# A change to a kernel

A Trainium2 kernel in Tile. Each change is traced through the code before it is run; then its result is given, and at the end why.

## The inputs

From the reference program:

~~~python
D_MODEL = 1024
BATCH = 1
SEQ = 512
DEPTH = 1
GRID_W = 64
CTX_LEN = 256
MIX_W = D_MODEL
NA_HEADS = 8
NA_HEAD_DIM = 64
NA_W = NA_HEADS * NA_HEAD_DIM
NA_KH = 8
NA_KW = 16
SGU_GROUPS = 8
SGU_W = MIX_W - NA_W
SGU_GROUP_DIM = SGU_W // SGU_GROUPS
SGU_CHUNK = 128
IN_COLS = 3 * NA_W + 2 * SGU_W
N_GROUPS = 4
EXPERTS_PER_GROUP = 4
N_EXPERTS = N_GROUPS * EXPERTS_PER_GROUP
TOP_K = 2
D_EXPERT = D_MODEL // 2
N_MOD = 6
EPS = 1e-6
DEPTH_2 = 2
D_MIX = D_MODEL
D_CONV = D_MIX // 4
D_LRU = D_MIX // 4
D_ATTN = D_MIX // 2
CONV_KERNEL = 31
LRU_HEADS = 4
LRU_HEAD_DIM = D_LRU // LRU_HEADS
LRU_CONV = 4
LRU_C = 8.0
HEAD_DIM = 64
N_Q_HEADS = D_ATTN // HEAD_DIM
N_KV_HEADS = 2
GQA_REP = N_Q_HEADS // N_KV_HEADS
KV_DIM = N_KV_HEADS * HEAD_DIM
WINDOW = 128
BLOCK = 128
REL_BUCKETS = 32
REL_MAX_DIST = 128
D_FF = 2816
ALPHA = (2.0 * DEPTH_2) ** 0.25
BETA = (8.0 * DEPTH_2) ** -0.25
LN_EPS = 1e-5
D_IN = 2 * D_CONV + 2 * D_LRU + D_ATTN + 2 * KV_DIM
def setup_inputs(seed=0):
    out = dict(first_inputs(seed))
    for name, value in second_inputs(seed + 1).items():
        if name != "x":
            out[name + "_2"] = value
    return out
def setup_inputs(seed=0):
    import zlib
    import numpy as np
    out = dict(_drawn_inputs(seed))
    spreads = {}
    factors = {'q_gain': 8.0,
     'k_gain': 8.0,
     'rpb': 8.0,
     'sgu_ln': 200.0,
     'sgu_b': 200.0,
     'out_gain': 16.587,
     'rg_b': 200.0,
     're_b': 200.0,
     'conv_dw_b_2': 8.0,
     'conv_ln_g_2': 3.138,
     'conv_ln_b_2': 8.0,
     'lru_conv_b_2': 3.857,
     'lru_ba_2': 64.0,
     'lru_bx_2': 31.638,
     'attn_sinks_2': 23.436,
     'rg_w': 2.889,
     're_w': 3.533,
     'w1': 2.746,
     'rel_bias_2': 2.782}
    for name, (base, spread) in spreads.items():
        noise = np.random.default_rng([zlib.crc32(name.encode()), seed]).standard_normal(out[name].shape)
        drawn = base * np.exp(spread * noise) if base else spread * noise
        out[name] = __import__('jax').numpy.asarray(drawn.astype(out[name].dtype))
    for name, factor in factors.items():
        out[name] = (out[name] * factor).astype(out[name].dtype)
    return out
~~~

## The kernel

This version passes the check below. Parts that the changes do not touch are left out, as marked.

~~~python
from contextlib import ExitStack, contextmanager
import numpy as np
import concourse.bass as bass
from concourse import mybir
F32 = mybir.dt.float32
F32R = mybir.dt.float32r
I32 = mybir.dt.int32
AF = mybir.ActivationFunctionType
OP = mybir.AluOpType
AX = mybir.AxisListType
P = 128
D = 1024
S = 512
KD = D // P
ND = 512
# ... lines 16 to 25 left out
HALVES = (slice(0, 256), slice(256, 512))
SETS = {"natural_log_exp_and_others": (AF.Exp, AF.Ln),
        "gelu_apprx_tanh_and_others": (AF.Gelu_apprx_tanh, AF.Tanh), "silu_and_others": (AF.Silu, AF.Tanh)}
AHEAD = 210
WAIT = mybir.DependencyInfo(mybir.DependencyClass.Sync, mybir.DependencyReason.DATA)
# ... lines 31 to 37 stand in the diff
C_J = 668
C_DUM = 676
C_BASE = 678
C_SEG = 696
C_W = 776
# ... lines 43 to 47 left out
class Weights(list):
# ... lines 49 to 52 left out
class Pieces:
    def __init__(self, c, src):
        self.c, self.src = c, src
# ... lines 56 to 59 left out
class Core:
    def __init__(self, tc, stack, a):
        self.tc, self.nc, self.a = tc, tc.nc, a
        pool = lambda name, bufs, **k: stack.enter_context(tc.tile_pool(name=name, bufs=bufs, reuse_waits="tile", **k))
        self.cst = pool("cst", 1)
        self.keep = pool("keep", 1)
        self.rawp = pool("raw", 2)
        self.spl = pool("spl", 4)
        self.tmp = pool("tmp", 9)
        self.xs = pool("xs", 4)
        self.psum = None
        self.dram = pool("dram", 1, space=bass.MemoryType.DRAM)
        nc = self.nc
        self.cs = self.cst.tile([P, KD, 2], F32, name="cs")
        nc.scalar.dma_start(self.cs, a["cc"])
        self.k = self.cst.tile([P, C_W], F32, name="consts")
        nc.scalar.dma_start(self.k, a["consts"])
        self.ident = self.k[:, C_ID:C_ID + P]
        self.ones = self.k[:, C_ONE:C_ONE + P]
        self.eps6 = self.cst.tile([P, 1], F32, name="eps6")
        nc.vector.memset(self.eps6, 1e-6)
        self.eps5 = self.cst.tile([P, 1], F32, name="eps5")
        nc.vector.memset(self.eps5, 1e-5)
        self.vecs = self.cst.tile([P, a["vecs"].shape[1]], F32, name="vecs")
        nc.scalar.dma_start(self.vecs, a["vecs"])
        self.v2 = self.cst.tile([P, V_W], F32, name="vecs2")
        nc.scalar.dma_start(self.v2, a["vecs2"])
        self.tiny = self.cst.tile([P, 1], F32, name="tiny")
        nc.vector.memset(self.tiny, 1e-18)
        self.few, self.loads = 0, []
        self.more_raws()
        self.ahead = AHEAD
        self.forget_table()
    @contextmanager
    def banks(self, **tags):
        with self.tc.tile_pool(name="psum", bufs=1, space=bass.MemoryType.PSUM, reuse_waits="tile") as pool:
# ... lines 96 to 98 left out
    def ps(self, name):
        pool, tags = self.psum
        tag = name if name in tags else "any"
        return pool.tile([P, 512], F32, name=name, tag=tag, bufs=tags[tag])
    def t(self, name="t", dtype=F32, shape=(P, 512)):
        return self.tmp.tile(list(shape), dtype, name=name, tag="t")
# ... lines 105 to 115 left out
            r = pool.tile([P, 2048], F32, name="raw", tag=tag)
# ... lines 117 to 127 left out
    def chunk(self, src, n=2048, room=None):
        with self.tc.high_priority(offset=self.ahead):
            r = self.load(src, n) if src.space == bass.MemoryType.DRAM else src
            w = Weights()
            for o in range(0, n, PIECE):
                m = min(PIECE, n - o)
                if room is None:
                    h = self.spl.tile([P, PIECE], F32R, name="wh", tag="wh")
                    l = self.spl.tile([P, PIECE], F32R, name="wl", tag="wl")
                else:
                    h, l = room(o)
                self.split(h[:, :m], l[:, :m], r[:, o:o + m])
                w.append((h, l))
        return w
    def first_chunks(self, src, early):
        w = Weights()
        def step(j):
            h = self.spl.tile([P, PIECE], F32R, name="wh", tag="wh")
            l = self.spl.tile([P, PIECE], F32R, name="wl", tag="wl")
            self.split(h, l, r[j // 2][:, j % 2 * PIECE:(j % 2 + 1) * PIECE])
            w.append((h, l))
        with self.tc.high_priority(offset=self.ahead):
            r = [self.load(src[j], 2048) for j in range(2)]
            for j in range(early):
                step(j)
        return w, [lambda j=j: step(j) for j in range(early, 4)]
    def split(self, h, l, x):
        self.nc.scalar.copy(h, x)
        self.nc.vector.tensor_sub(l, x, h.bitcast(F32))
    def mm3(self, ps, ah, al, bh, bl, first, last):
        mm = self.nc.tensor.matmul
        if bl is None:
            mm(ps, al.bitcast(F32), bh, start=first, stop=False)
            mm(ps, ah.bitcast(F32), bh, start=False, stop=last)
            return
        mm(ps, al, bh, start=first, stop=False)
        mm(ps, ah, bl, start=False, stop=False)
        mm(ps, ah, bh, start=False, stop=last)
    def rstd(self, out, ssq, n, eps):
        nc = self.nc
        w = out.free_size()
        if w > 64:
            y, q = self.t("rs0")[:, :w], self.t("rs1")[:, :w]
        else:
            small = self.cst.tile([P, 2, w], F32, name="rss", tag="rss%d" % w, bufs=2)
            y, q = small[:, 0], small[:, 1]
        self.act(y, ssq, AF.Ln, bias=self.eps6 if eps == 1e-6 else self.eps5, scale=1.0 / n)
        self.act(y, y, AF.Exp, scale=-0.5)
        nc.vector.tensor_mul(q, y, y)
        nc.vector.scalar_tensor_tensor(q, ssq, n * eps, q, op0=OP.add, op1=OP.mult)
        nc.vector.tensor_scalar(q, q, -0.5 / n, 1.5, op0=OP.mult, op1=OP.add)
        nc.vector.tensor_mul(out, y, q)
# ... lines 180 to 186 left out
    def act(self, out, x, func, **more):
# ... lines 188 to 190 left out
        self.users.append(i)
    def queue(self, later, earlier):
        if earlier is not None:
            self.tc.add_manual_dep(later.ins, earlier.ins.name, QUEUED)
    def forget_table(self):
        self.tab, self.loaded, self.users = None, None, []
    def new_xs(self, name):
# ... lines 198 to 227 stand in the diff
    for k in range(KD):
        sq = c.t("sq")
        nc.scalar.square(sq[:, :n], x[:, k])
        nc.tensor.matmul(ps[:, :n], c.ones, sq[:, :n], start=k == 0, stop=k == KD - 1)
    rs = c.t("rs")
    c.rstd(rs[:, :n], ps[:, :n], D, 1e-6)
    for k in range(KD):
        nc.vector.tensor_mul(x[:, k], x[:, k], rs[:, :n])
def modulate(c, x, n, cols, cond, hi, lo):
    nc = c.nc
    for k in range(KD):
        sc, sh = cols[:, 0, k, cond:cond + 1], cols[:, 1, k, cond:cond + 1]
        h = c.t("h")[:, :n]
        nc.scalar.activation(hi(k), x[:, k], AF.Identity, bias=sh, scale=sc)
        nc.vector.tensor_scalar(h, x[:, k], sc, sh, op0=OP.mult, op1=OP.add)
        nc.vector.tensor_sub(lo(k), h, hi(k).bitcast(F32))
def head_norm(c, ps, ms, n, gain):
    rs = c.t("hrs")
    c.rstd(rs[:, :n], ms[:, :n], 64, 1e-6)
# ... lines 247 to 253 stand in the diff
        phase.enter_context(c.banks(any=8))
        cs = c.cs
        with tc.high_priority():
            for half in range(2):
                xload = nc.sync.dma_start(x[:, half * 4:half * 4 + 4], a["xT"][:, half * 4:half * 4 + 4])
        c.act(cs, cs, AF.Silu)
        nc.vector.memset(cst, 0.0)
        nc.vector.tensor_copy(cst[:, :, 0:2], cs)
        cols = c.cst.tile([P, 2, KD, 2], F32, name="cols")
        pc = c.ps("cols")
        hh, hl = c.new_xs("hh"), c.new_xs("hl")
        rms_in(c, x, S)
        with tc.tile_pool(name="early", bufs=6, reuse_waits="tile") as early, tc.issue_after(xload.ins):
            c.more_raws((early, "raw", 6), own_first=True)
# ... lines 268 to 275 stand in the diff
            ready = nc.vector.tensor_scalar_add(cols[:, 0], cols[:, 0], 1.0)
            xc = c.rawp.tile([P, KD, CTX], F32, name="xc", tag="raw")
            nc.sync.dma_start(xc, a["ctxT"])
            c.more_raws()
        R = st.enter_context(tc.tile_pool(name="attn", bufs=1, reuse_waits="tile"))
        R2 = st.enter_context(tc.tile_pool(name="attn2", bufs=4, reuse_waits="tile"))
        R3 = st.enter_context(tc.tile_pool(name="attn3", bufs=3, reuse_waits="tile"))
# ... lines 283 to 291 left out
        qh = [RQ.tile([P, 4, P], F32R, name="qh", tag="q") for _ in range(4)]
        ql = [RQ.tile([P, 4, P], F32R, name="ql", tag="q") for _ in range(4)]
        late = []
        def heads(w, xh, xl, n, gain, done):
            ps = [c.ps("ph") for _ in range(2)]
            for k in range(KD):
# ... lines 298 to 300 left out
            sq = [c.t("hsq") for _ in range(2)]
            for mm in range(2):
                nc.scalar.square(sq[mm][:, :n], ps[mm][:, :n])
            late.append((ps, sq, n, gain, done))
        def finish():
            if late:
                ps, sq, n, gain, done = late.pop()
                ms = [c.ps("hms") for _ in range(2)]
                for mm in range(2):
                    nc.tensor.matmul(ms[mm][:, :n], c.k[:, C_BLK:C_BLK + P], sq[mm][:, :n], start=True, stop=True)
                for mm in range(2):
                    done(mm, head_norm(c, ps[mm], ms[mm], n, gain)[:, :n])
        def put_q(m, v):
            c.split(qh[m].rearrange("p t (r c) -> p t r c", r=8), ql[m].rearrange("p t (r c) -> p t r c", r=8),
                    v.rearrange("p (r t c) -> p t r c", r=8, t=4))
        hch = R3.tile([P, KD, CTX], F32R, name="hch", tag="b8")
        hcl = R3.tile([P, KD, CTX], F32R, name="hcl", tag="b8")
        for half in range(2):
            w = c.chunk(a["w_q"][half])
            heads(w, lambda k: at(hh, k), lambda k: at(hl, k), S, qg, lambda mm, v, half=half: put_q(2 * half + mm, v))
            if half == 0:
# ... lines 322 to 324 left out
        for half in range(2):
            w = c.chunk(a["w_k"][half])
            heads(w, lambda k: at(hh, k), lambda k: at(hl, k), S, kg,
                  lambda mm, v, half=half: c.split(kh[:, 2 * half + mm], kl[:, 2 * half + mm], v))
            heads(w, lambda k: hch[:, k], lambda k: hcl[:, k], CTX, kg,
                  lambda mm, v, half=half: c.split(kch[:, 2 * half + mm], kcl[:, 2 * half + mm], v))
        def tokens(w, sh, sl):
            ps = c.ps("tok")
            for k in range(KD):
# ... lines 334 to 337 left out
        w = [c.chunk(a["w_v"][half]) for half in range(2)]
        for i in range(4):
            v = c.t("v")
            nc.scalar.copy(v, own(w, i))
            finish()
            nc.gpsimd.dma_start(v_dram[i * P:(i + 1) * P, :], v)
        vc = R.tile([P, 2, ND], F32, name="vc")
        for i in range(2):
            nc.scalar.copy(vc[:, i], tokens(w, lambda k: hch[:, k, i * P:(i + 1) * P], lambda k: hcl[:, k, i * P:(i + 1) * P]))
        vw = c.keep.tile([P, 4, 2, ND], F32, name="vw", tag="x")
        grid = v_dram.rearrange("(r c) n -> r c n", c=64)
# ... lines 349 to 351 left out
        gate = R3.tile([P, 4, ND], F32, name="gate", tag="b8")
        vn = R3.tile([P, 4, ND], F32, name="vn", tag="b8")
        mv = R.tile([P, 4, 2], F32, name="mv")
        og = c.vecs[:, 2:10]
        held = {}
        def weights(name):
            held["w"] = [c.chunk(a[name][half]) for half in range(2)]
        def vs_tile(i):
            if i == 0:
                weights("w_vs")
            c.act(vn[:, i], own(held["w"], i), AF.Gelu_apprx_tanh)
            bs = c.t("bs")
            nc.vector.bn_stats(bs[:, 0:6], vn[:, i])
            nc.vector.bn_aggr(mv[:, i], bs[:, 0:6])
        def u_tile(i):
            if i == 0:
                weights("w_u")
            c.act(gate[:, i], own(held["w"], i), AF.Gelu_apprx_tanh)
        def sgu_norm():
            lnb = c.t("lnb")
            nc.gpsimd.dma_start(lnb, a["sgu_ln"].partition_broadcast(P))
            c.rstd(mv[:, :, 1], mv[:, :, 1], 1, 1e-6)
# ... lines 374 to 404 stand in the diff
            sc = [c.ps("sc") for _ in range(2)]
            for part in range(2):
                for step in range(3):
                    for e in range(2):
                        pr = slice(e * 64, e * 64 + 64)
                        q = (ql, qh, qh)[step][m][pr, t]
                        if part == 0:
# ... lines 412 to 418 stand in the diff
                s = sc[e].rearrange("p (a k) -> p a k", a=2)
                nc.vector.tensor_tensor_reduce(out=s, in0=s, in1=held[m][e][:, var:4:3 - var], scale=1.0, scalar=-3e38,
                                               op0=OP.add, op1=OP.max, accum_out=s8[:, 0, e:e + 1])
            nc.vector.tensor_scalar_mul(s8[:, 1], s8[:, 0], -1.0)
            prob = []
            for e in range(2):
                prob.append(ring[(m * 8 + t * 2 + e) // 4 % 2][:, (m * 8 + t * 2 + e) % 4])
# ... lines 426 to 455 stand in the diff
                b = R2.tile([P, 4, 256], F32, name="bias", tag="bias")
                nc.gpsimd.dma_start(b[:, 0:3], a["rpb"][2 * m + e])
                nc.gpsimd.memset(b[:, 3], 0.0)
                held[m].append(b)
        for i in range(4):
            vs_tile(i)
        with tc.issue_after(ready.ins):
# ... lines 463 to 470 stand in the diff
            ring = [c.xs.tile([P, 4, 512], F32, name="ring", tag="xs") for _ in range(2)]
            ready = [(s, scores(*s)) for s in steps[:2]]
# ... lines 473 to 497 stand in the diff
            c.split(at(yh, m), at(yl, m), y)
        phase.close()
    return yh, yl
def moe_route(c, lg, R, between):
    nc = c.nc
    T = lambda name, *shape, dtype=F32: R.tile([P] + list(shape), dtype, name=name, tag=name)
    X = AX.X
    k4 = lambda o, *shape: c.k[:, o:o + shape[-1]].unsqueeze(1).to_broadcast([P] + list(shape))
    last = lambda ap, n: ap.unsqueeze(len(ap.shape)).to_broadcast(list(ap.shape) + [n])
# ... lines 507 to 520 left out
    for j, oh in enumerate((oh1, oh2)):
# ... lines 522 to 524 left out
    nc.scalar.copy(tri1[:, 0:P], c.k[:, C_TRI:C_TRI + P])
    nc.scalar.copy(tri1[:, P:2 * P], c.ones)
    both = tri1[:, 2 * P:2 * P + 5 * NE]
    nc.vector.tensor_scalar(both[:, 64:], c.ones[:, 0:NE], 0.0, None, op0=OP.mult)
    between(nc.vector.tensor_add(both[:, 0:64], A2[:, 0], A2[:, 1]))
    ps = c.ps("rank")
# ... lines 531 to 533 left out
    def chosen(v, name):
# ... lines 535 to 538 left out
        else:
            nc.vector.tensor_mul(p.rearrange("p (j i) e -> p j i e", j=2), a.rearrange("p (j i) e -> p j i e", j=2),
                                 v.unsqueeze(1).to_broadcast([P, 2, 4, NE]))
        nc.vector.tensor_reduce(o, p, axis=X, op=OP.add)
        return o
    eid = chosen(c.k[:, C_EID:C_EID + NE].unsqueeze(1), "eid")
# ... lines 545 to 571 left out
    nc.vector.scalar_tensor_tensor(rw, eid, float(P), rk, op0=OP.mult, op1=OP.add)
# ... lines 573 to 586 left out
    pt = c.ps("table")
# ... lines 588 to 611 left out
    first = T("first", FIXED, dtype=I32)
# ... lines 613 to 630 left out
    def rows(v, name):
# ... lines 632 to 635 left out
FIXED = 3
PRE = 13
class Expert:
    def __init__(self, c, R, rows, w, src, g_f, hf_dram, x_dram):
        self.c, self.R, self.rows, self.w, self.g_f, self.x_dram, self.src = c, R, rows, w, g_f, x_dram, src
        self.g = R.tile([P, D], F32, name="hg", tag="d4", bufs=10)
        c.nc.gpsimd.indirect_dma_start(out=self.g, out_offset=None, in_=hf_dram,
                                       in_offset=bass.IndirectOffsetOnAxis(ap=rows, axis=0))
# ... lines 644 to 646 left out
    def turn(self):
# ... lines 648 to 650 left out
        for half in range(2):
            ps = c.ps("gT")
            for q in range(4):
                k = half * 4 + q
                nc.tensor.transpose(ps[:, q * P:(q + 1) * P], self.g[:, k * P:(k + 1) * P], c.ident)
            l = c.t("hTl", F32R)
            c.split(h[:, half * 4:half * 4 + 4], l.rearrange("p (k n) -> p k n", k=4), ps.rearrange("p (k n) -> p k n", k=4))
            self.hT += [(h[:, half * 4 + q], l[:, q * P:(q + 1) * P]) for q in range(4)]
    def up(self, w, *twin):
        c, nc = self.c, self.c.nc
        both = [(ex, c.ps("e%d" % w)) for ex in (self,) + twin]
        for half in range(2):
            wt = self.weights(w * 2 + half)
            for ex, ps in both:
                for q in range(4):
                    k = half * 4 + q
                    c.mm3(ps, *ex.hT[k], *wt.cols(q * 512, 512), k == 0, k == 7)
        for ex, ps in both:
# ... lines 669 to 673 left out
    def hidden(self):
        c, nc = self.c, self.c.nc
        ps = c.ps("hT")
        for q in range(4):
            nc.tensor.transpose(ps[:, q * P:(q + 1) * P], self.hid[:, q * P:(q + 1) * P], c.ident)
        self.act = c.t("ah", F32R), c.t("al", F32R)
        c.split(*self.act, ps)
    def down(self, *twin):
        c, R, nc = self.c, self.R, self.c.nc
        both = [(ex, [c.ps("y%d" % w) for w in range(2)]) for ex in (self,) + twin]
        for half in range(2):
            wt = self.weights(4 + half)
            for ex, acc in both:
                ah, al = ex.act
                for q in range(2):
                    k = half * 2 + q
# ... lines 690 to 692 left out
        for ex, acc in both:
            ex.y = [R.tile([P, D], F32R if twin else F32, name="y", tag="d4", bufs=10) for _ in range(2 if twin else 1)]
            for w in range(2):
                col = slice(w * 512, w * 512 + 512)
                y = c.t("yt") if twin else ex.y[0][:, col]
                nc.vector.scalar_tensor_tensor(y, acc[w], ex.w, ex.g_f[:, col], op0=OP.mult, op1=OP.mult)
                if twin:
                    c.split(ex.y[0][:, col], ex.y[1][:, col], y)
    def scatter(self):
        self.c.nc.gpsimd.indirect_dma_start(out=self.x_dram, out_offset=bass.IndirectOffsetOnAxis(ap=self.rows, axis=0),
                                            in_=self.y[0], in_offset=None, compute_op=OP.add)
def first_rest(c, yh, yl, ada_dram, hf_dram, x_dram):
    nc, tc, a = c.nc, c.tc, c.a
    with ExitStack() as st:
        st.enter_context(c.banks(any=8))
# ... lines 708 to 716 stand in the diff
        nc.sync.dma_start(x, a["xtok"])
        rw = R.tile([P, KD, 20], F32, name="rw")
        nc.gpsimd.dma_start(rw, a["rw"])
        c.rb = R.tile([P, 20], F32, name="rb")
        nc.gpsimd.dma_start(c.rb, a["rb"].partition_broadcast(P))
# ... lines 722 to 731 left out
        def scaled(i, nh):
            col = slice(nh * 512, nh * 512 + 512)
            h = hx[i, nh] = c.t("hx")
            nc.vector.tensor_mul(h, x[:, i, col], bcs["sc_f"][:, col])
            sq = c.t("sq")
            nc.scalar.activation(sq, x[:, i, col], AF.Square, accum_out=s4[:, nh, i:i + 1])
        def norm(i):
# ... lines 739 to 741 left out
            c.rstd(f, f, D, 1e-6)
        def ready_input(i, after=None):
            hf = d4("hf")
            for nh in range(2):
                col = slice(nh * 512, nh * 512 + 512)
                c.queue(nc.vector.scalar_tensor_tensor(hf[:, col], hx[i, nh], scale[:, i:i + 1], bcs["sh_f"][:, col],
                                                       op0=OP.mult, op1=OP.add), after)
            nc.scalar.dma_start(hf_dram[i * P:(i + 1) * P, :], hf)
        def router(g, nh, h):
            ps = c.ps("hfT")
            for q in range(4):
                nc.tensor.transpose(ps[:, q * P:(q + 1) * P], h[:, q * P:(q + 1) * P], c.ident)
            hT = c.t("hT")
            nc.scalar.copy(hT, ps)
# ... lines 756 to 758 left out
        bias = R.tile([P, 20], F32, name="bias")
# ... lines 760 to 763 left out
        for nh in range(2):
            col = slice(nh * 512, nh * 512 + 512)
            acc = [c.ps("wo") for _ in range(4)]
            for half in range(2):
                w = c.chunk(a["w_out"][nh, half])
                for i in range(4):
                    tok = slice(i * P, (i + 1) * P)
                    for q in range(4):
                        k = order[half * 4 + q]
                        c.mm3(acc[i], at(yh, k)[:, tok], at(yl, k)[:, tok], *w.cols(q * 512, 512),
# ... lines 774 to 776 left out
                        nc.vector.tensor_mul(t, acc[i], bcs["g_a"][:, col])
# ... lines 778 to 804 left out
        first, places, more, ids = moe_route(c, lg, R, lambda i: ready_input(3, i))
# ... lines 806 to 816 left out
        def overflow():
            tables, _ = (c.loaded, c.users), c.forget_table()
# ... lines 819 to 836 left out
        ready = [place(e) for e in range(3)]
# ... lines 838 to 875 left out
        first, steps = c.first_chunks(a["w_gu"][0], 2)
        hots = []
        for ex in ready[NE - 1:]:
            row = c.cst.tile([P, 1], F32, name="row", tag="row", bufs=2)
            nc.vector.tensor_copy(row, ex.rows)
            hot = c.t("hot", F32R)
            for i in range(4):
                nc.vector.tensor_scalar(hot[:, i * P:(i + 1) * P], c.k[:, C_IOTA:C_IOTA + P], float(i * P),
                                        row, op0=OP.add, op1=OP.is_equal)
# ... lines 885 to 896 left out
class Norm:
    def __init__(self, c, x, col, nxt, early):
        self.c, self.x, self.col, self.out, self.nxt, self.early = c, x, col, None, nxt, early
        self.S, self.Q = c.t("S"), c.t("Q")
    def add(self, d, y, sl=slice(0, S), hurry=False):
        with self.c.tc.high_priority(offset=150 if hurry else 0):
            self.sums(d, y, sl)
    def sums(self, d, y, sl):
# ... lines 905 to 915 left out
    def finish(self, sl):
        c, nc, x = self.c, self.c.nc, self.x
        last = self.nxt is None
        steps = []
# ... lines 920 to 924 left out
        mu, rs = self.mu[:, sl], self.rs[:, sl]
        with c.tc.high_priority(offset=150 if sl == HALVES[1] else 0):
# ... lines 927 to 950 left out
    nc.tensor.matmul(pS, c.ones, s, start=True, stop=True)
    nc.tensor.matmul(pQ, c.ones, q, start=True, stop=True)
# ... lines 953 to 957 left out
    ps = [c.ps("ft") for _ in range(4)]
# ... lines 959 to 965 left out
    ps = []
# ... lines 967 to 971 left out
def ffn(c, x, xh, xl, w, i, nxt):
    nc, tc, a = c.nc, c.tc, c.a
    with tc.tile_pool(name="ffn", bufs=1, reuse_waits="tile") as R:
# ... lines 975 to 981 left out
        ps = first_tiles(c, w, xh, xl)
# ... lines 983 to 997 left out
def softplus_cols(c):
    nc = c.nc
    T = lambda name: c.cst.tile([P, 4], F32, name=name, tag="sp", bufs=6)
# ... lines 1001 to 1009 left out
    for _ in range(4):
# ... lines 1011 to 1024 left out
def mixer(c, x, xh, xl, w, i, nxt):
    nc, tc, a = c.nc, c.tc, c.a
    v2 = c.v2
    with ExitStack() as st:
        R = st.enter_context(tc.tile_pool(name="mix", bufs=1, reuse_waits="tile"))
# ... lines 1030 to 1094 left out
        for t, ps in enumerate(project(2)):
# ... lines 1096 to 1098 left out
        ps = project(6)
# ... lines 1100 to 1111 left out
        for m, ps in enumerate(project(4)):
# ... lines 1113 to 1115 left out
        yh, yl = c.new_xs("yh"), c.new_xs("yl")
        def scores(h, n):
            lo = 1 if n == 0 else 0
            w = 256 - lo * P
            tok, key = slice(n * P, (n + 1) * P), slice((n - 1 + lo) * P, (n + 1) * P)
            sm = c.cst.tile([P, 4, 2, 2], F32, name="sm", tag="sm", bufs=3)
            sc = [c.ps("sc") for _ in range(2)]
            for e in range(2):
                for step in range(3):
                    for g in range(2):
                        pr = slice(g * 64, g * 64 + 64)
                        q, k = ((ql, kh), (qh, kl), (qh, kh))[step]
                        nc.tensor.matmul(sc[g][:, e * 256:e * 256 + w], q[2 * h + e][pr, tok], k[pr, key], start=step == 0, stop=step == 2)
            for g in range(2):
                for e in range(2):
                    s = sc[g][:, e * 256:e * 256 + w]
                    nc.vector.tensor_tensor_reduce(out=s, in0=s, in1=bt[:, g * 4 + 2 * h + e, lo * P:], scale=1.0, scalar=-3e38,
                                                   op0=OP.add, op1=OP.max, accum_out=sm[:, 3, g, e:e + 1])
            h2 = slice(2 * h, 2 * h + 2)
            nc.vector.scalar_tensor_tensor(sm[:, 0], sm[:, 3], -1.0, nsink[:, :, h2], op0=OP.mult, op1=OP.min)
            nc.vector.tensor_add(sm[:, 2], sm[:, 0], sink[:, :, h2])
            prob = []
            for g in range(2):
                prob.append(R.tile([P, S], F32, name="p", tag="p", bufs=6))
                for e in range(2):
                    c.act(prob[g][:, e * 256:e * 256 + w], sc[g][:, e * 256:e * 256 + w], AF.Exp,
                                         bias=sm[:, 0, g, e:e + 1], accum_out=sm[:, 1, g, e:e + 1])
            c.act(sm[:, 2], sm[:, 2], AF.Exp)
            nc.vector.tensor_add(sm[:, 1], sm[:, 1], sm[:, 2])
            nc.vector.reciprocal(sm[:, 3], sm[:, 1])
            for g in range(2):
                for e in range(2):
                    v = prob[g][:, e * 256:e * 256 + w]
                    if steps.index((h, n)) < 0:
                        nc.scalar.mul(v, v, sm[:, 3, g, e:e + 1])
                    else:
                        nc.vector.tensor_scalar_mul(v, v, sm[:, 3, g, e:e + 1])
            return prob
        def values(h, n, prob):
            lo = 1 if n == 0 else 0
            tok = slice(n * P, (n + 1) * P)
            pt = []
            for g in range(2):
                pT = c.ps("pT")
                for kt in range(lo, 2):
                    for e in range(2):
                        src = e * 256 + (kt - lo) * P
                        nc.tensor.transpose(pT[:, (kt * 2 + e) * P:(kt * 2 + e + 1) * P], prob[g][:, src:src + P], c.ident)
                pt.append(c.t("pt"))
                nc.scalar.copy(pt[g][:, lo * 256:], pT[:, lo * 256:])
            po = c.ps("po")
            for kt in range(lo, 2):
                for g in range(2):
                    nc.tensor.matmul(po[g * 64:g * 64 + 64, 0:256], vt[:, n - 1 + kt, g * 64:g * 64 + 64],
                                     pt[g][:, kt * 256:kt * 256 + 256], start=kt == lo, stop=kt == 1)
            c.split(yh[1][:, 2 * h:2 * h + 2, tok], yl[1][:, 2 * h:2 * h + 2, tok],
                    po[:, 0:256].rearrange("p (e q) -> p e q", e=2))
# ... lines 1173 to 1179 left out
        steps = [(h, n) for h in range(2) for n in range(4)]
        ready = [(s, scores(*s)) for s in steps[:2]]
# ... lines 1182 to 1186 left out
        def first_out(part, tiles=range(4), sl=slice(0, S)):
# ... lines 1188 to 1190 left out
        for j in range(8):
# ... lines 1192 to 1199 left out
            s, prob = ready.pop(0)
# ... lines 1201 to 1213 left out
        for t in range(2):
            T = th[t]
# ... lines 1216 to 1229 left out
            lru.append(m2("hs"))
            nc.vector.tensor_tensor_scan(lru[t], u, q, 0.0, op0=OP.mult, op1=OP.add)
        mu, rs = m2("cmu"), m2("crs")
        token_stats(c, Sc, Qc, 2 * P, mu, rs, c.ps("pS"), c.ps("pQ"))
        first_out(early, range(2, 4))
        w.append(w3)
        split = [[c.ps("yo") for _ in range(2)] for _ in range(2)]
        out = lambda q, sl: split[q - 4][sl == HALVES[1]][:, sl] if q in (4, 5) else yo[q][:, sl]
        for sl in HALVES:
            first_out(early, range(4, 6), sl)
        for t in range(2):
            nc.vector.tensor_sub(acc[:, t], acc[:, t], mu)
            nc.vector.tensor_mul(acc[:, t], acc[:, t], rs)
        for t in range(2):
            c.act(gb[t], gb[t], AF.Gelu_apprx_tanh)
            nc.vector.scalar_tensor_tensor(lru[t], lru[t], 0.5, gb[t], op0=OP.mult, op1=OP.mult)
            c.split(at(yh, 2 + t), at(yl, 2 + t), lru[t])
        for t in range(2):
            s = c.t("s")
            c.act(s, acc[:, t], AF.Tanh, bias=lnh[:, 0, t:t + 1], scale=lnh[:, 1, t:t + 1])
            nc.scalar.activation(acc[:, t], acc[:, t], AF.Identity, bias=lnh[:, 0, t:t + 1], scale=lnh[:, 1, t:t + 1])
            nc.vector.scalar_tensor_tensor(acc[:, t], s, 1.0, acc[:, t], op0=OP.add, op1=OP.mult)
            c.split(at(yh, t), at(yl, t), acc[:, t])
# ... lines 1253 to 1255 left out
        w.append(c.chunk(a["w_out2"][i, 3]))
        yo += [None, None] + [c.ps("yo") for _ in range(2)]
# ... lines 1258 to 1263 left out
def second(c, x, xh, xl, w):
    gu, wi = c.a["w_gu"], c.a["w_in2"]
    phases = [(ffn, 0, gu[0]), (mixer, 0, wi[0]), (ffn, 1, gu[1]), (ffn, 2, gu[2]), (mixer, 1, wi[1]), (ffn, 3, gu[3])]
    with c.banks(any=6,yo0=2):
        for j, (phase, i, _) in enumerate(phases):
# ... lines 1269 to 1276 left out
def host(i):
    f = lambda n: np.asarray(i[n], np.float32)
    o = {}
    tT = lambda m: m.T.reshape(KD, P, -1).transpose(1, 0, 2)
    x = f("x")[0]
    o["xT"] = tT(x)
    o["xtok"] = x.reshape(4, P, D).transpose(1, 0, 2)
    o["ctxT"] = tT(f("ctx")[0])
    o["cc"] = np.stack([f("c")[0], f("c_ctx")]).reshape(2, KD, P).transpose(2, 1, 0)
    perm = [2, 3, 0, 1, 4, 5, 6, 7, 8, 9, 10, 11]
# ... lines 1287 to 1293 stand in the diff
    for n, s in (("w_v", 1024), ("w_u", 1536), ("w_vs", 2048)):
        o[n] = moving(w[:, s:s + 512], 4)
    r, cl, kr, kl = np.meshgrid(np.arange(8), np.arange(16), np.arange(8), np.arange(32), indexing="ij")
    col = lambda t: (16 * t + cl, WIN0[t] + kl)
    tabs = []
    for t in (0, 1, 3):
# ... lines 1300 to 1302 left out
        tabs.append(np.where(ok, f("rpb")[0][:, kr - r + 7, np.clip(k - q + 15, 0, 30)], np.float32(NEG)).reshape(8, P, 256))
    o["rpb"] = np.stack(tabs, 2)
    o["sgu_ln"] = f("sgu_ln")
    o["sgu_w"] = f("sgu_w")[0].transpose(2, 0, 1)
    wo = f("w_out")[0].reshape(2, 4, P, 2, 512)[::-1]
    o["w_out"] = wo.transpose(3, 0, 2, 1, 4).reshape(2, 2, P, 2048)
    o["rw"] = np.concatenate([f("rg_w")[0], f("re_w")[0].transpose(1, 0, 2).reshape(D, NE)], 1).reshape(KD, P, 20).transpose(1, 0, 2)
    o["rb"] = np.concatenate([f("rg_b")[0], f("re_b")[0].reshape(-1)])[None]
    for n in ("w1", "w3"):
        o[n] = f(n)[0].reshape(NE, 2, 4, P, DE).transpose(0, 1, 3, 2, 4).reshape(NE, 2, P, 2048)
    o["w2"] = f("w2")[0].reshape(NE, 2, 2, P, D).transpose(0, 1, 3, 2, 4).reshape(NE, 2, P, 2048)
    col = lambda n: f(n).reshape(-1, P).T
    o["w_gu"] = np.stack([f("ffn_w_gate_2").reshape(4, KD, P, NF, P), f("ffn_w_up_2").reshape(4, KD, P, NF, P)], 1) \
        .transpose(0, 4, 3, 1, 2, 5).reshape(4, NF, P, 2048)
    o["w_d"] = f("ffn_w_down_2").reshape(4, NF, P, KD, P).transpose(0, 3, 2, 1, 4).reshape(4, KD, P, NF * P)
    w = f("w_in_2")
    tiles = [w[:, :, j * P:(j + 1) * P] for j in range(8)]
    q = w[:, :, 1024:1536].reshape(2, D, 2, 4, 64).transpose(0, 1, 3, 2, 4).reshape(2, D, 4, P)
    tiles = [tiles[j] for j in (0, 2, 1, 3, 4, 5, 6, 7)] + [q[:, :, m] for m in range(4)] + [w[:, :, 1536:1664], w[:, :, 1664:1792]]
    o["w_in2"] = np.stack(tiles, 1).reshape(2, 7, 2, KD, P, P).transpose(0, 1, 4, 2, 3, 5).reshape(2, 7, P, 2048)
    w = f("w_out_2")
    w = np.concatenate([w[:, :512], w[:, 512:].reshape(2, 2, 4, 64, D).transpose(0, 2, 1, 3, 4).reshape(2, 512, D)], 1)
    for n in ("w_gu", "w_in2"):
        first = o[n][:, :2].reshape(-1, 2, P, 2, 2, 4, P).transpose(0, 4, 2, 5, 1, 3, 6)
        o[n] = np.concatenate([first.reshape(-1, 2, P, 2048), o[n][:, 2:]], 1)
    o["w_out2"] = w.reshape(2, KD, P, 4, 2, P).transpose(0, 3, 2, 4, 1, 5).reshape(2, 4, P, 2048)
    blk = np.zeros((2, 2, 2, 2, 64, 2, 64), np.float32)
    for j, n in enumerate(("lru_wa_2", "lru_wx_2")):
        v = f(n).reshape(2, 2, 2, 64, 64)
        for h in range(2):
            blk[:, j, :, h, :, h, :] = v[:, :, h]
    o["lru_w"] = blk.reshape(2, 2, 2, P, P).transpose(0, 3, 1, 2, 4)
# ... lines 1335 to 1338 left out
    o["vecs2"] = np.concatenate([
        col("ln_g_2"), col("ln_b_2"),
        f("conv_dw_w_2").reshape(2, 31, 2, P).transpose(3, 0, 2, 1).reshape(P, 124),
        col("conv_dw_b_2"), col("conv_ln_g_2"), col("conv_ln_b_2"),
        f("lru_conv_w_2").reshape(2, 4, 2, P).transpose(3, 0, 2, 1).reshape(P, 16),
        col("lru_conv_b_2"), col("lru_ba_2"), col("lru_bx_2"), col("lru_lambda_2"),
        np.broadcast_to(f("attn_sinks_2").reshape(1, 16), (P, 16))], 1)
    two = lambda v: np.concatenate([v, v])[:, None]
    o["vecs"] = np.concatenate([two(f("q_gain")[0]), two(f("k_gain")[0]), f("out_gain")[0].reshape(KD, P).T, f("sgu_b")[0].T,
                                b_ada[:4].reshape(16, P).T], 1)
    k = np.zeros((P, C_W), np.float32)
    k[:, C_ID:C_ID + P] = np.eye(P)
    k[:, C_ONE:C_ONE + P] = 1
# ... lines 1352 to 1360 stand in the diff
    k[:, C_J:C_J + NOV + 1] = np.arange(NOV + 1)
    k[:, C_DUM] = S + np.arange(P)
    k[:, C_SEG:C_SEG + 80] = np.arange(80) % 4 > 0
    o["consts"] = k
# ... lines 1365 to 1367 left out
        c = Core(tc, st, a)
        first_block_out = first_block(c)
        second(c, *first_block_out)
def first_block(c):
# ... lines 1372 to 1382 stand in the diff
    import concourse.tile as tile
    from concourse.bass_utils import run_bass_kernel_spmd
    arrays = host(inputs)
    nc = bacc.Bacc("TRN2", target_bir_lowering=False, num_devices=1)
    a = {n: nc.dram_tensor("in_" + n, v.shape, mybir.dt.from_np(v.dtype), kind="ExternalInput").ap() for n, v in arrays.items()}
    a["o"] = nc.dram_tensor("out", (P, KD, S), F32, kind="ExternalOutput").ap()
# ... lines 1389 to 1392 left out
    return np.ascontiguousarray(o.transpose(1, 0, 2).reshape(D, S).T)[None]
~~~

## The check

Each version is built for the chip and then run in the instruction-level simulator with its race detector on. The run must end, and the outputs must be finite and agree with the reference within bounds. A version can fail by a data race, a semaphore race, a deadlock, NaN or inf, wrong values, a read of memory that it has not written, or a refusal by the build. The simulator fills memory that was never written with NaN and refuses most reads of bytes that still belong to an earlier tile. Tile gives a tile its slot at its first write; tiles of one tag take their slots in the order in which the code first writes them, while other ready work may be reordered; a deadlock over slots is found when the kernel is built.

## Change 1, to the kernel above

~~~diff
--- before.py
+++ after.py
@@ -31,7 +31,6 @@
 QUEUED = mybir.DependencyInfo(mybir.DependencyClass.NoSync, mybir.DependencyReason.DATA)
 WIN0 = (0, 8, 24, 32)
 C_ID, C_ONE, C_BLK, C_TRI, C_IOTA = 0, 128, 256, 384, 512
-C_SEL = 640
 C_SEL2 = 641
 C_TOK = 644
 C_EID = 652
@@ -198,30 +197,36 @@
         return [self.xs.tile([P, 4, 512], F32R, name=name, tag="xs") for _ in range(2)]
 def at(xs, k):
     return xs[k // 4][:, k % 4]
-def ada_row(c, cst, j, bias=None):
+def ada_row(c, cst, j, pin=lambda i: i):
     nc = c.nc
     ps = c.ps("ada")
     row = c.t("row")
-    if bias is not None:
-        nc.gpsimd.memset(row[64:128, :], 0.0)
-        nc.gpsimd.dma_start(row[96:97, :], bias)
     with c.tc.high_priority(offset=c.ahead):
         w = [c.load(c.a["w_ada"][j, half], 2048) for half in range(2)]
     for half in range(2):
         for k in range(4):
-            g = slice(k % 2 * 64, k % 2 * 64 + 64)
-            nc.tensor.matmul(ps[g, :], cst[:, half * 4 + k], w[half][:, k * 512:(k + 1) * 512],
-                             start=half == 0 and k < 2, stop=half == 1 and k > 1)
-    nc.scalar.copy(row[0:66, :], ps[0:66, :])
+            pin(nc.tensor.matmul(ps[k * 32:k * 32 + 32, :], cst[:, half * 4 + k], w[half][:, k * 512:(k + 1) * 512],
+                                 start=half == 0, stop=half == 1))
+    nc.scalar.copy(row[0:98, :], ps[0:98, :])
     return row
-def ada_store(c, cst, j, dst):
-    nc = c.nc
-    row = ada_row(c, cst, j, c.a["b_ada"][j - 4:j - 3, :])
-    ps = c.ps("adab")
-    nc.tensor.matmul(ps[0:1, :], c.k[0:97, C_SEL:C_SEL + 1], row[0:97, :], start=True, stop=True)
-    out = c.t("adao")
-    nc.scalar.copy(out[0:1, :], ps[0:1, :])
-    nc.gpsimd.dma_start(dst, out[0:1, :])
+class Condition:
+    ORDER = (4, 5, 8, 9, 6, 7, 10, 11)
+    def __init__(self, c, cst, sums_dram, rows_dram):
+        self.c, self.cst, self.sums, self.dst = c, cst, sums_dram, rows_dram
+    def chunk(self, n, pin):
+        c, nc = self.c, self.c.nc
+        row = ada_row(c, self.cst, self.ORDER[n], pin)
+        nc.gpsimd.dma_start(self.sums[n], row[0:97:32, :])
+        if n % 4 == 3:
+            part = n // 4
+            t, out = c.t("sums"), c.t("rows")[0:16, 0:P]
+            nc.gpsimd.dma_start(out, c.a["b_ada"][part])
+            for q in range(4):
+                nc.gpsimd.dma_start(t[q * 4:q * 4 + 4, :].rearrange("q (a p) -> q a p", a=4),
+                                    self.sums[part * 4 + q].rearrange("a (q p) -> q a p", p=P))
+            for a in range(4):
+                nc.vector.tensor_add(out, out, t[0:16, a * P:(a + 1) * P])
+            nc.gpsimd.dma_start(self.dst[part].rearrange("r (q p) -> (r q) p", p=P), out)
 def rms_in(c, x, n):
     nc = c.nc
     ps = c.ps("ssq")
@@ -247,7 +252,7 @@
     o = c.t("hn")
     c.nc.vector.scalar_tensor_tensor(o[:, :n], ps[:, :n], gain, rs[:, :n], op0=OP.mult, op1=OP.mult)
     return o
-def first_attention(c, x, cst, v_dram, ada_dram):
+def first_attention(c, x, cst, v_dram, sums_dram, ada_dram):
     nc, tc, a = c.nc, c.tc, c.a
     with ExitStack() as st:
         phase = ExitStack()
@@ -268,8 +273,8 @@
             for j in range(4):
                 row = ada_row(c, cst, j)
                 for q in range(4):
-                    nc.tensor.matmul(pc[:, (j * 4 + q) * 2:(j * 4 + q) * 2 + 2], row[0:66, q * P:(q + 1) * P],
-                                     c.k[0:66, C_SEL2:C_SEL2 + 2], start=True, stop=True)
+                    nc.tensor.matmul(pc[:, (j * 4 + q) * 2:(j * 4 + q) * 2 + 2], row[0:98, q * P:(q + 1) * P],
+                                     c.k[0:98, C_SEL2:C_SEL2 + 2], start=True, stop=True)
             bias = c.vecs[:, V_ADA:V_ADA + 16].unsqueeze(2).to_broadcast([P, 16, 2])
             both = cols.rearrange("p a k n -> p (a k) n")
             nc.vector.tensor_add(both, pc[:, 0:32].rearrange("p (k n) -> p k n", n=2), bias)
@@ -374,31 +379,36 @@
             for i in range(4):
                 nc.vector.tensor_scalar(vn[:, i], vn[:, i], mv[:, i, 0:1], mv[:, i, 1:2], op0=OP.subtract, op1=OP.mult)
                 nc.vector.tensor_mul(vn[:, i], vn[:, i], lnb)
-        def sgu_mix():
-            sgw = R3.tile([P, 8, P], F32, name="sgw", tag="b8")
-            nc.gpsimd.dma_start(sgw, a["sgu_w"])
-            for g in range(8):
-                po = c.ps("mix")[:, :256].rearrange("p (n d) -> p n d", n=4)
-                nc.tensor.matmul(po, sgw[:, g], vn[:, :, g * 64:(g + 1) * 64], start=True, stop=True)
+        def sgu_mix(g2):
+            if g2 == 0:
+                held["sgw"] = R3.tile([P, 8, P], F32, name="sgw", tag="b8")
+                nc.gpsimd.dma_start(held["sgw"], a["sgu_w"])
+            ps = c.ps("mix")
+            for g in range(2 * g2, 2 * g2 + 2):
+                po = ps[:, g % 2 * 256:g % 2 * 256 + 256].rearrange("p (n d) -> p n d", n=4)
+                pin(nc.tensor.matmul(po, held["sgw"][:, g], vn[:, :, g * 64:(g + 1) * 64], start=True, stop=True))
+            for g in range(2 * g2, 2 * g2 + 2):
+                po = ps[:, g % 2 * 256:g % 2 * 256 + 256].rearrange("p (n d) -> p n d", n=4)
                 go = gate[:, :, g * 64:(g + 1) * 64]
                 nc.vector.scalar_tensor_tensor(go, po, c.vecs[:, 10 + g:11 + g], go, op0=OP.add, op1=OP.mult)
+        def sgu_scale():
             ss = R.tile([P, 4], F32, name="ss")
             for i in range(4):
                 junk = c.t("junk")
                 nc.scalar.activation(junk, gate[:, i], AF.Square, accum_out=ss[:, i:i + 1])
             c.rstd(ss, ss, ND, 1e-6)
             for i in range(4):
-                nc.vector.tensor_scalar_mul(gate[:, i], gate[:, i], ss[:, i:i + 1])
-        def sgu_out():
-            held["y1"] = [c.xs.tile([P, 4, 512], F32R, name="y1", tag="xs") for _ in range(2)]
-            for m in range(4):
-                ps = c.ps("gT")
-                for i in range(4):
-                    nc.tensor.transpose(ps[:, i * P:(i + 1) * P], gate[:, i, m * P:(m + 1) * P], c.ident)
-                y = c.t("ysg")
-                nc.vector.tensor_scalar_mul(y, ps, og[:, 4 + m:5 + m])
-                c.split(held["y1"][0][:, m], held["y1"][1][:, m], y)
-        store = lambda j: ada_store(c, cst, j, ada_dram[j - 4:j - 3, :])
+                nc.scalar.mul(gate[:, i], gate[:, i], ss[:, i:i + 1])
+        def sgu_out(m):
+            if m == 0:
+                held["y1"] = [c.xs.tile([P, 4, 512], F32R, name="y1", tag="xs") for _ in range(2)]
+            ps = c.ps("gT")
+            for i in range(4):
+                pin(nc.tensor.transpose(ps[:, i * P:(i + 1) * P], gate[:, i, m * P:(m + 1) * P], c.ident))
+            h, l = held["y1"][0][:, m], held["y1"][1][:, m]
+            nc.scalar.mul(h, ps, og[:, 4 + m:5 + m])
+            nc.vector.scalar_tensor_tensor(l, ps, og[:, 4 + m:5 + m], h.bitcast(F32), op0=OP.mult, op1=OP.subtract)
+        pin = tc.keep_in_program_order
         on = []
         def scores(m, t):
             w = WIN0[t]
@@ -412,7 +422,7 @@
                             k = (kh, kl, kh)[step][pr, m].rearrange("p (r c) -> p r c", c=64)[:, :, w:w + 32]
                         else:
                             k = (kch, kcl, kch)[step][pr, m]
-                        nc.tensor.matmul(sc[e][:, part * 256:part * 256 + 256], q, k, start=step == 0, stop=step == 2)
+                        pin(nc.tensor.matmul(sc[e][:, part * 256:part * 256 + 256], q, k, start=step == 0, stop=step == 2))
             s8 = c.cst.tile([P, 4, 2], F32, name="s8", tag="s8", bufs=4)
             var = (0, 1, 1, 2)[t]
             for e in range(2):
@@ -426,30 +436,36 @@
                 c.act(prob[e], sc[e], AF.Exp, bias=s8[:, 1, e:e + 1], accum_out=s8[:, 2, e:e + 1])
             nc.vector.reciprocal(s8[:, 3], s8[:, 2])
             for e in range(2):
-                nc.vector.tensor_scalar_mul(prob[e], prob[e], s8[:, 3, e:e + 1])
+                nc.scalar.mul(prob[e], prob[e], s8[:, 3, e:e + 1])
             return prob
-        def values(m, t, prob):
-            if t == 0:
-                held["o"] = c.ps("o")
+        def turned(prob):
             pt = []
             for e in range(2):
                 pT = c.ps("pT")
                 for j in range(4):
-                    nc.tensor.transpose(pT[:, j * P:(j + 1) * P], prob[e][:, j * P:(j + 1) * P], c.ident)
+                    pin(nc.tensor.transpose(pT[:, j * P:(j + 1) * P], prob[e][:, j * P:(j + 1) * P], c.ident))
                 pt.append(c.t("pt"))
-                if e == 0:
-                    nc.scalar.copy(pt[e], pT)
-                else:
-                    nc.vector.tensor_copy(pt[e], pT)
+                nc.vector.tensor_copy(pt[e], pT)
+            return pt
+        def values(m, t, pt):
+            if t == 0:
+                held["o"] = c.ps("o")
             for j in range(4):
                 v = vw[:, t, j] if j < 2 else vc[:, j - 2]
                 for e in range(2):
-                    nc.tensor.matmul(held["o"][e * 64:e * 64 + 64, t * P:(t + 1) * P], v[:, m * P + e * 64:m * P + e * 64 + 64],
-                                     pt[e][:, j * P:(j + 1) * P], start=j == 0, stop=j == 3)
+                    pin(nc.tensor.matmul(held["o"][e * 64:e * 64 + 64, t * P:(t + 1) * P],
+                                         v[:, m * P + e * 64:m * P + e * 64 + 64],
+                                         pt[e][:, j * P:(j + 1) * P], start=j == 0, stop=j == 3))
             if t == 3:
                 on.append(RQ.tile([P, S], F32, name="on", tag="q"))
                 nc.scalar.copy(on[m].rearrange("p (r t c) -> p t r c", r=8, t=4),
                                held["o"].rearrange("p (t r c) -> p t r c", t=4, r=8))
+        def squares(m):
+            if m == 0:
+                held["msq"] = c.ps("msq")
+            sq = c.t("osq")
+            nc.scalar.square(sq, on[m])
+            pin(nc.tensor.matmul(held["msq"], c.ones, sq, start=m == 0, stop=m == 3))
         def bias(m):
             held[m] = []
             for e in range(2):
@@ -463,8 +479,14 @@
             c.sp = softplus_cols(c)
         for i in range(4):
             u_tile(i)
+            if i == 1:
+                sgu_norm()
         phase.close()
-        fill = [sgu_norm, sgu_mix] + [lambda j=j: store(j) for j in range(4, 12)]
+        cond = Condition(c, cst, sums_dram, ada_dram)
+        extra = {1 + g: [lambda g=g: sgu_mix(g)] for g in range(4)}
+        extra[5] = [sgu_scale]
+        extra.update({7 + m: [lambda m=m: sgu_out(m)] for m in range(4)})
+        extra[14] = [lambda m=m: squares(m) for m in range(3)]
         with c.banks(sc=4, pT=2, o=1, any=1):
             steps = [(m, t) for m in range(4) for t in range(4)]
             bias(0)
@@ -473,25 +495,20 @@
             for j, (m, t) in enumerate(steps):
                 if t == 0 and m < 3:
                     bias(m + 1)
-                if j % 3 != 2 and fill:
-                    fill.pop(0)()
-                if j == 13:
-                    sgu_out()
+                for f in extra.get(j, ()):
+                    f()
+                s, prob = ready.pop(0)
+                pt = turned(prob)
                 if j + 2 < 16:
-                    with tc.high_priority(offset=0):
-                        ready.append((steps[j + 2], scores(*steps[j + 2])))
-                s, prob = ready.pop(0)
-                with tc.high_priority(offset=0):
-                    values(*s, prob)
+                    ready.append((steps[j + 2], scores(*steps[j + 2])))
+                if j in (0, 2, 4, 6, 8, 10, 12, 13):
+                    cond.chunk((j + 1) // 2, pin)
+                values(*s, pt)
+            squares(3)
+            rs = c.t("ors")
+            c.rstd(rs, held["msq"], ND, 1e-6)
         phase.enter_context(c.banks(any=8))
         yh, yl = [[c.xs.tile([P, 4, 512], F32R, name="y0", tag="xs"), y1] for y1 in held["y1"]]
-        msq = c.ps("msq")
-        for m in range(4):
-            sq = c.t("osq")
-            nc.vector.tensor_mul(sq, on[m], on[m])
-            nc.tensor.matmul(msq, c.ones, sq, start=m == 0, stop=m == 3)
-        rs = c.t("ors")
-        c.rstd(rs, msq, ND, 1e-6)
         for m in range(4):
             y = c.t("yna")
             nc.vector.scalar_tensor_tensor(y, on[m], og[:, m:m + 1], rs, op0=OP.mult, op1=OP.mult)
@@ -708,9 +725,9 @@
         R = st.enter_context(tc.tile_pool(name="moe", bufs=1, reuse_waits="tile"))
         d4 = lambda name: R.tile([P, D], F32, name=name, tag="d4", bufs=10)
         bcs = {}
-        for j, n in enumerate(("g_a", "sh_f", "sc_f", "g_f")):
+        for j, n in enumerate(("g_a", "sc_f", "sh_f", "g_f")):
             bcs[n] = d4(n)
-            row = ada_dram[2 * j:2 * j + 2, :].rearrange("a n -> (a n)").unsqueeze(0)
+            row = ada_dram[j // 2][j % 2 * 2:j % 2 * 2 + 2, :].rearrange("a n -> (a n)").unsqueeze(0)
             nc.gpsimd.dma_start(bcs[n], row.partition_broadcast(P))
         nc.vector.tensor_scalar_add(bcs["sc_f"], bcs["sc_f"], 1.0)
         x = c.keep.tile([P, 4, D], F32, name="xtok", tag="x")
@@ -1287,7 +1304,7 @@
     moving = lambda w, kt: w.reshape(w.shape[0] // (kt * P), kt, P, w.shape[1]).transpose(0, 2, 1, 3).reshape(-1, P, kt * w.shape[1])
     o["w_ada"] = f("w_ada")[0].reshape(2, 4, P, 12, 512).transpose(3, 0, 2, 1, 4).reshape(12, 2, P, 2048)[perm]
     b_ada = f("b_ada")[0].reshape(12, 512)[perm]
-    o["b_ada"] = b_ada[4:]
+    o["b_ada"] = b_ada[list(Condition.ORDER)].reshape(2, 16, P)
     w = f("w_in")[0]
     still = lambda w: w.reshape(KD, P, -1, 2, P).transpose(2, 1, 3, 0, 4).reshape(-1, P, 2048)
     o["w_q"], o["w_k"] = still(w[:, :512]), still(w[:, 512:1024])
@@ -1352,9 +1369,8 @@
     k[:, C_BLK:C_BLK + P] = np.kron(np.eye(2), np.ones((64, 64)))
     k[:, C_TRI:C_TRI + P] = np.triu(np.ones((P, P)), 1)
     k[:, C_IOTA:C_IOTA + P] = np.arange(P)
-    k[[0, 64, 96], C_SEL] = 1
-    k[[0, 64], C_SEL2] = 1
-    k[[1, 65], C_SEL2 + 1] = 1
+    k[0:128:32, C_SEL2] = 1
+    k[1:128:32, C_SEL2 + 1] = 1
     k[:, C_TOK:C_TOK + 8] = np.arange(8) % 4 * P + np.arange(P)[:, None] - S
     k[:, C_BASE:C_BASE + NE] = NE - 1 - np.arange(NE)
     k[:, C_EID:C_EID + NE] = np.arange(NE)
@@ -1372,11 +1388,12 @@
     v_dram = c.dram.tile([S, ND], F32, name="v_dram")
     hf_dram = c.dram.tile([S + P, D], F32, name="hf_dram")
     x_dram = c.dram.tile([S + P, D], F32, name="x_dram")
-    ada_dram = c.dram.tile([8, 512], F32, name="ada_dram")
+    ada_dram = [c.dram.tile([4, 512], F32, name="ada_dram%d" % j) for j in range(2)]
+    sums_dram = [c.dram.tile([4, 512], F32, name="sums_dram%d" % j) for j in range(8)]
     x = c.keep.tile([P, KD, S], F32, name="xT", tag="x")
     with c.tc.tile_pool(name="first", bufs=1, reuse_waits="tile") as first:
-        cst = first.tile([P, KD, 64], F32, name="cst")
-        yh, yl = first_attention(c, x, cst, v_dram, ada_dram)
+        cst = first.tile([P, KD, 32], F32, name="cst")
+        yh, yl = first_attention(c, x, cst, v_dram, sums_dram, ada_dram)
     return first_rest(c, yh, yl, ada_dram, hf_dram, x_dram)
 def kernel(**inputs):
     import concourse.bacc as bacc
~~~

### Trace

1. The hunks in order.
- Constants: `C_SEL` goes.
- `ada_row`: four 32-partition PSUM outputs replace two of 64; the copy covers `row[0:98]`; the bias path goes.
- `Condition` replaces `ada_store`: DRAM `sums`, tmp tiles `row`, `sums`, `rows`, four vector adds, store to `ada_dram[part]`.
- `cols` matmuls contract over 98 partitions.
- `sgu_mix(g2)`, `sgu_scale`, `sgu_out(m)` split out; banks "mix" and "gT" fall under tag `any`.
- `pin = tc.keep_in_program_order` wraps TensorE instructions.
- `turned` split from `values`; `squares` holds "msq".
- `sgu_norm` moves between `u_tile(1)` and `u_tile(2)`.
- New step loop; `msq` and `rs` move inside `banks(sc=4, pT=2, o=1, any=1)`.
- `first_rest`, host `b_ada`, `C_SEL2`, DRAM tiles, `cst` now `[P, KD, 32]`.

2. `ada_row`. lhsT `cst[:, half*4+k]` is [128, 32]; output `ps[k*32:k*32+32]` starts at 0, 32, 64, 96. The Trainium skill, page "TensorE: Matmul & The Clock Gate", gives these four as the column tile starts and measures a 4×4 packing. Four groups share one bank: does a `start` clear a neighbour's bits? The Trainium skill, page "PSUM — Partial Sum Buffer", says the cleared region is the bank times the quadrants written, and M=32 writes one quadrant. Half 0 starts quadrant k, half 1 adds to it. All 128 partitions are written, so `ps[0:98]` is defined; `nc.vector.memset(cst, 0.0)` zeroes columns 2..31.

3. `cols`. `k[0:128:32, C_SEL2] = 1` picks rows 0, 32, 64, 96 and the next column picks 1, 33, 65, 97. Row 97 lies inside 0:98. The four partial sums over k-tiles (0,4), (1,5), (2,6), (3,7) add to the full product for each condition.

4. `chunk` indices. `(j + 1) // 2` for j = 0, 2, 4, 6, 8, 10, 12, 13 gives 0, 1, 2, 3, 4, 5, 6, 7. `row[0:97:32, :]` names partitions 0, 32, 64, 96 through dim 0, four rows into a [4, 512] tile. The one-row step rule binds compute engines; this operand belongs to a DMA, and a builder check on it is not printed. At n=3: `sums[q]` element (a, q'·128+p) lands in `t[4q+q', a·128+p]`. Partitions 0..15 are fully written by four DMAs. `out[4q+q', p]` holds `b_ada[ORDER].reshape(2, 16, P)[part]`, row 4r+q' being chunk r, columns q'·128 onward. The store `"r (q p) -> (r q) p"` undoes that. Both inputs of `tensor_add` start at partition 0.

5. Order. Before, ada rows 4..11 were g_a (4,5), sh_f (6,7), sc_f (8,9), g_f (10,11). `ORDER` makes part 0 = (4,5,8,9), part 1 = (6,7,10,11). In `first_rest`, j=0 reads `ada_dram[0][0:2]` as g_a, j=1 `[0][2:4]` as sc_f, j=2 `[1][0:2]` as sh_f, j=3 `[1][2:4]` as g_f. The names match, and both parts are stored (j=6, j=13) before that.

6. The single `any` slot, in code order: j=0 ada0; j=1 mix0; j=2 mix1, ada1; j=3 mix2; j=4 mix3, ada2; j=6 ada3; j=7 gT0; j=8 gT1, ada4; j=9 gT2; j=10 gT3, ada5; j=12 ada6; j=13 ada7; j=14 msq. Does `msq`, live from j=14 to `c.rstd(rs, held["msq"], ...)`, block a later `any` tile? "sc", "pT" and "o" have their own tags, and no ada, mix or gT follows j=13. Each earlier tile's readers (the `row` copy, the gate update, the split) depend only on code written before them, so each slot is released without waiting on a later pinned matmul.

7. `sgu_mix`. Two matmuls with `start=True, stop=True` write columns 0:256 and 256:512 of one bank. The second start clears bits only and nothing accumulates afterwards. g runs 0..7 over g2 = 0..3, bias column 10+g as before. `gate` is written by all four `u_tile` calls and `vn` is normalised by `sgu_norm`, which needs `mv` and `vn` from the four `vs_tile` calls. Tag `b8`, bufs 3: hch, hcl, gate, vn, sgw in unchanged order; sgw needs the slot of hch or hcl, whose printed readers all precede the step loop. `own` and lines 334 to 337 are left out.

8. tmp slots, bufs 9. At i=1 `sgu_norm` holds `lnb`, while `rstd` with width 4 uses `rss4`. In the loop, j=6 and j=13 are the fullest: pt, pt, row, sums, rows are five live tiles, and the pt readers in `values` come after `chunk` but need no new tmp tile. `rs` plus `rs0`, `rs1` make three at the end; `rs` lives in SBUF and survives the closing of the bank pool.

9. xs slots, bufs 4. `ring` takes two. `y1` now takes two at j=7 rather than 13; hh and hl (four slots) are dead after `u_tile(3)`. `y0` takes the ring slots after step 15. Ring index: step j, head e uses (2j+e)//4 % 2, column (2j+e) % 4, period four steps. Step j+2 is written after `turned` of step j in code, with j+1 pending, so three of four positions are in use at most.

10. `sc`, bufs 4: scores(j+2) reuses the banks of step j, released by its Exp, which precedes. `pT`, bufs 2: freed by the vector copies. `o`: now allocated in `values` at t=0; first written after the copy to `on[m-1]`. Bias, bufs 4: `bias(m+1)` at t=0 needs the slots of m−1, last read by scores(4m−1), coded at j=4m−3.

11. `squares`. At j=14, m = 0, 1, 2 read `on[0..2]`, written at j = 3, 7, 11. `squares(3)` follows `values` at j=15. The group stays open while other banks accumulate, and no other start hits its bank. `on` takes a `q` slot; the RQ pool line is left out, and `on[m]` still follows scores of (m,3) in code.

12. `sgu_out`. `nc.scalar.mul(h, ps, og...)` writes float32r with a per-partition scale; `l = ps·og − h` has one PSUM input, one SBUF input and an SBUF scalar, which is legal for VectorE. The read of `h` orders it after the scalar read of the bank. `sgu_scale` at j=5 follows mix3 at j=4 and precedes gT0 at j=7. The value equals the former split.

13. `pin`. The Trainium skill does not say what `keep_in_program_order` does. Edges in code order point forward only, and steps 6 to 10 found every slot release earlier in code than the write needing it, so no cycle forms from the printed lines. The raw slots for `w_ada` loads are in lines left out.

14. Weighing. No fault follows from the printed code. The riskiest new access is the long-held `held["msq"]` in the one `any` bank, closed by `if j in (0, 2, 4, 6, 8, 10, 12, 13)`, which ends all other `any` users before j=14. Residual risk lies in a build refusal of the strided `row[0:97:32, :]` or the quadrant-96 output, then a slot deadlock under pinning. The forecast is a pass.

Verdict before the run: it passes the check (chance of passing: 77 in 100).

### Result

The version passed the check. It also gave the right result on a Trainium2 chip.

## Why change 1 passed

A near version deadlocked:

~~~text
DeadlockException: Deadlock detected!
Tile xtok_2495 (needed by I-2496, InstDMACopy from kernel.py::735) is waiting for a slot of tag 'x' of pool 'keep' (bufs=1); all of that tag's slots are held by vw_1112.
Tile raw_2518 (needed by I-2519, InstDMACopy from kernel.py::116) is waiting for a slot of tag 'raw' (without tag= or offset=, a tile's tag is its name) of pool 'raw' (bufs=2); all of that tag's slots are held by raw_2386, raw_2388.
Tile ada_2384 (needed by I-2390, InstMatmult from kernel.py::208) is waiting for a slot of tag 'any' of pool 'psum' (bufs=1); all of that tag's slots are held by msq_2360.
[cut]
~~~

From that version to this one:

~~~diff
--- before.py
+++ after.py
@@ -218,14 +218,13 @@
         row = ada_row(c, self.cst, self.ORDER[n], pin)
         nc.gpsimd.dma_start(self.sums[n], row[0:97:32, :])
-        if n % 4 == 0:
-            self.t = c.t("sums")
-        nc.gpsimd.dma_start(self.t[n % 4 * 4:n % 4 * 4 + 4, :].rearrange("q (a p) -> q a p", a=4),
-                            self.sums[n].rearrange("a (q p) -> q a p", p=P))
         if n % 4 == 3:
             part = n // 4
-            out = c.t("rows")[0:16, 0:P]
+            t, out = c.t("sums"), c.t("rows")[0:16, 0:P]
             nc.gpsimd.dma_start(out, c.a["b_ada"][part])
+            for q in range(4):
+                nc.gpsimd.dma_start(t[q * 4:q * 4 + 4, :].rearrange("q (a p) -> q a p", a=4),
+                                    self.sums[part * 4 + q].rearrange("a (q p) -> q a p", p=P))
             for a in range(4):
-                nc.vector.tensor_add(out, out, self.t[0:16, a * P:(a + 1) * P])
+                nc.vector.tensor_add(out, out, t[0:16, a * P:(a + 1) * P])
             nc.gpsimd.dma_start(self.dst[part].rearrange("r (q p) -> (r q) p", p=P), out)
 def rms_in(c, x, n):
@@ -503,6 +502,6 @@
                 if j + 2 < 16:
                     ready.append((steps[j + 2], scores(*steps[j + 2])))
-                if j % 2 == 0:
-                    cond.chunk(j // 2, pin)
+                if j in (0, 2, 4, 6, 8, 10, 12, 13):
+                    cond.chunk((j + 1) // 2, pin)
                 values(*s, pt)
             squares(3)
~~~

The easiest place to break is the PSUM tag `any`. It has one slot in `banks(sc=4, pT=2, o=1, any=1)`, and "ada", "mix", "gT" and "msq" all use it. `squares` first writes `held["msq"]` at j=14. The tile stays live through `squares(3)` and the `rstd` after the loop. The deciding rule is Tile's slot rule, named in the message: a tile waits at its first write until a slot of its tag is free.

The protecting line is `if j in (0, 2, 4, 6, 8, 10, 12, 13)`. The last `ada_row` comes at j=13, before `msq` takes the slot.

The near version had `if j % 2 == 0: cond.chunk(j // 2, pin)`, so chunk 7 fell at j=14, after the `extra` calls of that step. The message shows it: `ada_2384` waits for `any`, held by `msq_2360`. The release of `msq` needs `squares(3)`, whose matmul is pinned behind the ada matmuls, which likely closes the cycle (the message is cut). `raw_2386` and `raw_2388` are likely that chunk's two `w_ada` loads, left unread. `xtok_2495` waits on `vw_1112`, whose last readers are the `values` matmuls of j=14 and j=15. Before the change, `msq` sat under `any=8`, after the loop.

The trace in hindsight. Steps 6 and 14 decided it: they list the `any` users up to ada7 at j=13 and name the line that keeps them ahead of `msq`, the very wait in the near version's message. Step 8 is right with "five live tiles": at j=6 `turned` runs first, then `scores` of step 8 (no tmp tile), then `chunk`, giving pt, pt, row, sums, rows, so five stands. Two steps slip without touching the verdict. Step 10 says `o` is "now" allocated in `values` at t=0, but the earlier `values` already did that. Step 7 lists the `b8` tiles in the order of their `tile()` calls, while `vn` is first written before `gate`, since the `vs_tile` calls precede the `u_tile` calls; `sgw` still needs the slot of `hch` or `hcl`. The simulator and chip results settle the doubts on `row[0:97:32, :]`, the quadrant-96 output and pinning. Steps 7, 11 and 13 rested on left-out lines (`own`, the RQ pool, the raw slots); step 13 guessed what `keep_in_program_order` does.

To carry over. When an accumulator such as `msq` moves into a PSUM tag with one slot and stays live over several loop trips, list every first write under that tag by trip number, and check that none falls between the accumulator's first write and its last read.
